# A change to a kernel

A Trainium2 kernel in Tile. Each change is traced through the code before it is run; then its result is given, and at the end why.

## The reference

~~~python
import math
import jax, jax.numpy as jnp
from jax import lax
import numpy as np
D_MODEL = 1024
BATCH = 1
SEQ = 512
DEPTH = 2
D_MIX = D_MODEL
D_A = D_MIX // 2
D_B = D_MIX - D_A
G_A = 8
DG_A = D_A // G_A
H_B = 8
DH_B = D_B // H_B
CHUNK = 128
Q_BLOCK = 128
PROJ_COLS = 2 * D_A + 3 * D_B
PEER_HEADS = 8
PEER_DK = 128
PEER_HALF = PEER_DK // 2
N_KEYS = 128
N_EXPERTS = N_KEYS * N_KEYS
PEER_TOPK = 16
PEER_TOK_BLOCK = 128
EPS = 1e-6
kernel_name = "hybrid_gmlp_stickbreak_peer_adaln"
def rms_norm(x, g):
    xf = x.astype(jnp.float32)
    y = xf * lax.rsqrt(jnp.mean(xf * xf, axis=-1, keepdims=True) + EPS)
    return (y * g.astype(jnp.float32)).astype(x.dtype)
def group_rms_norm(x, g, n_groups):
    shp = x.shape
    xg = x.reshape(shp[:-1] + (n_groups, shp[-1] // n_groups))
    xf = xg.astype(jnp.float32)
    y = xf * lax.rsqrt(jnp.mean(xf * xf, axis=-1, keepdims=True) + EPS)
    y = y.reshape(shp) * g.astype(jnp.float32)
    return y.astype(x.dtype)
def chunked_gmlp(u, v, w_s, b_s):
    B, T, _ = v.shape
    nc = T // CHUNK
    vg = v.reshape(B, nc, CHUNK, G_A, DG_A).astype(jnp.float32)
    mu = jnp.mean(vg, axis=-1, keepdims=True)
    var = jnp.mean(jnp.square(vg - mu), axis=-1, keepdims=True)
    vn = ((vg - mu) * lax.rsqrt(var + EPS)).astype(v.dtype)
    w_causal = jnp.tril(w_s)
    s = jnp.einsum("gts,bnsgd->bntgd", w_causal, vn)
    s = s + jnp.transpose(b_s)[None, None, :, :, None]
    return u * s.reshape(B, T, D_A)
def stick_breaking_attention(q, k, v):
    B, H, T, d = q.shape
    scale = 1.0 / math.sqrt(d)
    outs = []
    for i in range(T // Q_BLOCK):
        t0 = i * Q_BLOCK
        kend = t0 + Q_BLOCK
        qb = q[:, :, t0:kend]
        kb = k[:, :, :kend]
        vb = v[:, :, :kend]
        z = jnp.einsum("bhtd,bhsd->bhts", qb, kb).astype(jnp.float32) * scale
        t_idx = t0 + jnp.arange(Q_BLOCK)[:, None]
        s_idx = jnp.arange(kend)[None, :]
        mask = s_idx < t_idx
        log1m = jnp.where(mask, jax.nn.log_sigmoid(-z), 0.0)
        tail = lax.cumsum(log1m, axis=3, reverse=True) - log1m
        a = jnp.where(mask, jnp.exp(jax.nn.log_sigmoid(z) + tail), 0.0)
        outs.append(jnp.einsum("bhts,bhsd->bhtd", a.astype(v.dtype), vb))
    return jnp.concatenate(outs, axis=2)
def peer_layer(h, w_q, k1, k2, u_tab, v_tab):
    B, T, D = h.shape
    q = jnp.einsum("btd,dk->btk", h, w_q).reshape(B, T, PEER_HEADS, PEER_DK)
    q1, q2 = q[..., :PEER_HALF], q[..., PEER_HALF:]
    s1 = jnp.einsum("bthd,nd->bthn", q1, k1)
    s2 = jnp.einsum("bthd,nd->bthn", q2, k2)
    v1, i1 = lax.top_k(s1, PEER_TOPK)
    v2, i2 = lax.top_k(s2, PEER_TOPK)
    cand = (v1[..., :, None] + v2[..., None, :]).reshape(B, T, PEER_HEADS, PEER_TOPK * PEER_TOPK)
    cidx = (i1[..., :, None] * N_KEYS + i2[..., None, :]).reshape(B, T, PEER_HEADS, PEER_TOPK * PEER_TOPK)
    sc, pos = lax.top_k(cand, PEER_TOPK)
    eidx = jnp.take_along_axis(cidx, pos, axis=-1)
    g = jax.nn.softmax(sc.astype(jnp.float32), axis=-1).astype(h.dtype)
    n_blk = (B * T) // PEER_TOK_BLOCK
    HK = PEER_HEADS * PEER_TOPK
    h_blk = h.reshape(n_blk, PEER_TOK_BLOCK, D)
    idx_blk = eidx.reshape(n_blk, PEER_TOK_BLOCK, HK)
    g_blk = g.reshape(n_blk, PEER_TOK_BLOCK, HK)
    def eval_block(args):
        hb, ib, gb = args
        ue = jnp.take(u_tab, ib, axis=0)
        act = jax.nn.gelu(jnp.einsum("tkd,td->tk", ue, hb))
        ve = jnp.take(v_tab, ib, axis=0)
        return jnp.einsum("tk,tkd->td", gb * act, ve)
    y = lax.map(eval_block, (h_blk, idx_blk, g_blk))
    return y.reshape(B, T, D)
def setup_inputs(seed: int = 0) -> dict:
    key = jax.random.key(seed)
    ks = jax.random.split(key, 20)
    f = jnp.float32
    L = DEPTH
    x = jax.random.normal(ks[0], (BATCH, SEQ, D_MODEL), f)
    c = jax.random.normal(ks[1], (BATCH, D_MODEL), f)
    ada_w = jax.random.normal(ks[2], (L, D_MODEL, 6 * D_MODEL), f) * (0.5 * D_MODEL ** -0.5)
    ada_b = jax.random.normal(ks[3], (L, 6 * D_MODEL), f) * 0.02
    norm1_g = 1.0 + 0.02 * jax.random.normal(ks[4], (L, D_MODEL), f)
    norm2_g = 1.0 + 0.02 * jax.random.normal(ks[5], (L, D_MODEL), f)
    w_in = jax.random.normal(ks[6], (L, D_MODEL, PROJ_COLS), f) * D_MODEL ** -0.5
    sgu_w = jax.random.normal(ks[7], (L, G_A, CHUNK, CHUNK), f) * CHUNK ** -0.5
    sgu_b = 1.0 + 0.02 * jax.random.normal(ks[8], (L, G_A, CHUNK), f)
    out_norm_a = 1.0 + 0.02 * jax.random.normal(ks[9], (L, D_A), f)
    out_norm_b = 1.0 + 0.02 * jax.random.normal(ks[10], (L, D_B), f)
    w_out = jax.random.normal(ks[11], (L, D_MIX, D_MODEL), f) * D_MIX ** -0.5
    peer_wq = jax.random.normal(ks[12], (L, D_MODEL, PEER_HEADS * PEER_DK), f) * D_MODEL ** -0.5
    peer_k1 = jax.random.normal(ks[13], (L, N_KEYS, PEER_HALF), f) * PEER_HALF ** -0.5
    peer_k2 = jax.random.normal(ks[14], (L, N_KEYS, PEER_HALF), f) * PEER_HALF ** -0.5
    peer_u = jax.random.normal(ks[15], (L, N_EXPERTS, D_MODEL), f) * D_MODEL ** -0.5
    peer_v = jax.random.normal(ks[16], (L, N_EXPERTS, D_MODEL), f) * PEER_HEADS ** -0.5
    final_g = 1.0 + 0.02 * jax.random.normal(ks[17], (D_MODEL,), f)
    return {"x": x, "c": c, "ada_w": ada_w, "ada_b": ada_b, "norm1_g": norm1_g,
            "norm2_g": norm2_g, "w_in": w_in, "sgu_w": sgu_w, "sgu_b": sgu_b,
            "out_norm_a": out_norm_a, "out_norm_b": out_norm_b, "w_out": w_out,
            "peer_wq": peer_wq, "peer_k1": peer_k1, "peer_k2": peer_k2,
            "peer_u": peer_u, "peer_v": peer_v, "final_g": final_g}
def reference(x, c, ada_w, ada_b, norm1_g, norm2_g, w_in, sgu_w, sgu_b,
              out_norm_a, out_norm_b, w_out, peer_wq, peer_k1, peer_k2,
              peer_u, peer_v, final_g):
    B, T, D = x.shape
    c_act = jax.nn.silu(c)
    for l in range(DEPTH):
        mod = jnp.einsum("bd,de->be", c_act, ada_w[l]) + ada_b[l]
        sh1, sc1, gt1, sh2, sc2, gt2 = [m[:, None, :] for m in jnp.split(mod, 6, axis=-1)]
        h = rms_norm(x, norm1_g[l]) * (1.0 + sc1) + sh1
        proj = jnp.einsum("btd,dc->btc", h, w_in[l])
        u_a = jax.nn.gelu(proj[..., :D_A])
        v_a = jax.nn.gelu(proj[..., D_A:2 * D_A])
        q_b = proj[..., 2 * D_A:2 * D_A + D_B]
        k_b = proj[..., 2 * D_A + D_B:2 * D_A + 2 * D_B]
        v_b = proj[..., 2 * D_A + 2 * D_B:]
        y_a = chunked_gmlp(u_a, v_a, sgu_w[l], sgu_b[l])
        to_heads = lambda z: z.reshape(B, T, H_B, DH_B).transpose(0, 2, 1, 3)
        y_b = stick_breaking_attention(to_heads(q_b), to_heads(k_b), to_heads(v_b))
        y_b = y_b.transpose(0, 2, 1, 3).reshape(B, T, D_B)
        y_mix = jnp.concatenate([group_rms_norm(y_a, out_norm_a[l], G_A),
                                 group_rms_norm(y_b, out_norm_b[l], H_B)], axis=-1)
        x = x + gt1 * jnp.einsum("btc,cd->btd", y_mix, w_out[l])
        h2 = rms_norm(x, norm2_g[l]) * (1.0 + sc2) + sh2
        x = x + gt2 * peer_layer(h2, peer_wq[l], peer_k1[l], peer_k2[l], peer_u[l], peer_v[l])
    return rms_norm(x, final_g)
_drawn_inputs = setup_inputs
def setup_inputs(seed=0):
    import zlib
    import numpy as np
    out = dict(_drawn_inputs(seed))
    spreads = {}
    factors = {'norm1_g': 4.634,
     'norm2_g': 4.761,
     'sgu_b': 8.0,
     'out_norm_a': 6.804,
     'out_norm_b': 6.781,
     'final_g': 2.866}
    for name, (base, spread) in spreads.items():
        noise = np.random.default_rng([zlib.crc32(name.encode()), seed]).standard_normal(out[name].shape)
        drawn = base * np.exp(spread * noise) if base else spread * noise
        out[name] = __import__('jax').numpy.asarray(drawn.astype(out[name].dtype))
    for name, factor in factors.items():
        out[name] = (out[name] * factor).astype(out[name].dtype)
    return out
~~~

## The kernel

This version passes the check below. Parts that the changes do not touch are left out, as marked.

~~~python
from collections import deque
from contextlib import ExitStack
import concourse.bass as bass
import concourse.tile as tile
from concourse import mybir
from concourse._compat import with_exitstack
from concourse.masks import make_identity
F32 = mybir.dt.float32
F32R = mybir.dt.float32r
# ... lines 10 to 15 stand in the diff
PSUM = bass.MemoryType.PSUM
DRAM = bass.MemoryType.DRAM
P = 128
L = 2
NC = 8
T = 512
# ... lines 22 to 28 stand in the diff
STARTS = [sum(ROWS[:i]) for i in range(16)]
NCAND = sum(ROWS)
PROJ = ["va"] * 4 + ["u"] * 4 + ["vb"] * 4 + ["q", "k"] * 4
class Stream:
    def __init__(self, nc, raw, part, entries, dma_ahead, prep_ahead):
        self.nc, self.raw, self.part = nc, raw, part
        self.src, self.loaded, self.ready = deque(entries), deque(), deque()
        self.da, self.pa = dma_ahead, prep_ahead
    def _load(self):
        kind, ap = self.src.popleft()
        r = self.raw.tile([P, 1024], F32, tag="raw", name="raw")
        self.nc.sync.dma_start(r, ap)
        self.loaded.append((kind, r))
    def _prep(self):
        kind, r = self.loaded.popleft()
        pool = self.part[kind]
        hi = pool.tile([P, 1024], F32R, tag=f"{kind}hi", name=f"{kind}hi")
        lo = pool.tile([P, 1024], F32R, tag=f"{kind}lo", name=f"{kind}lo")
        self.nc.scalar.activation(hi, r, AF.Copy)
        self.nc.vector.tensor_sub(lo, r, hi.bitcast(F32))
        self.ready.append((hi, lo))
    def fill(self):
        while self.src and len(self.loaded) < self.da:
            self._load()
        while self.loaded and len(self.ready) < self.pa and self.loaded[0][0] in self.part:
# ... lines 54 to 56 left out
    def get(self):
        if not self.ready:
            if not self.loaded:
                self._load()
            self._prep()
        t = self.ready.popleft()
        self.fill()
        return t
@with_exitstack
def tile_trunk(ctx, tc, a, dbg=None):
    nc = tc.nc
    V, S, G, PE = nc.vector, nc.scalar, nc.gpsimd, nc.tensor
    def dump(name, t):
        if dbg is not None and name in dbg:
            nc.sync.dma_start(dbg[name], t)
    const = ctx.enter_context(tc.tile_pool(name="const", bufs=1))
    keep = ctx.enter_context(tc.tile_pool(name="keep", bufs=1))
    rawp = ctx.enter_context(tc.tile_pool(name="rawp", bufs=5))
    wp = ctx.enter_context(tc.tile_pool(name="wp", bufs=3))
    dram = ctx.enter_context(tc.tile_pool(name="dram", bufs=1, space=DRAM))
    ones = const.tile([P, P], F32, name="ones")
    G.memset(ones, 1.0)
    negones = const.tile([P, P], F32, name="negones")
    G.memset(negones, -1.0)
    negtri = const.tile([P, P], F32, name="negtri")
    G.affine_select(out=negtri, in_=negones, pattern=[[-1, P]], compare_op=ALU.is_ge, fill=0.0, base=0, channel_multiplier=1)
    blk = const.tile([P, P], F32, name="blk")
    G.memset(blk, 0.0)
    G.memset(blk[0:64, 0:64], 1.0)
    G.memset(blk[64:128, 64:128], 1.0)
    eps = const.tile([P, 1], F32, name="eps")
# ... lines 88 to 93 stand in the diff
    G.memset(hide, -1.0e30)
    G.affine_select(out=hide, in_=hide, pattern=[[-1, P]], compare_op=ALU.is_ge, fill=0.0, base=0, channel_multiplier=1)
    ioT = const.tile([P, NK, 16], F16, name="ioT")
    G.iota(ioT, pattern=[[1, NK], [0, 16]], base=0, channel_multiplier=0, allow_small_or_imprecise_dtypes=True)
    xT = keep.tile([P, NC, T], F32, name="xT")
    for c in range(NC):
        nc.scalar.dma_start(xT[:, c, :], a["xT"][:, c, :])
    gv = keep.tile([P, 5, NC], F32, name="gv")
    nc.gpsimd.dma_start(gv, a["gv"])
    ong = keep.tile([P, L, NC], F32, name="ong")
    nc.gpsimd.dma_start(ong, a["ong"])
    adab = keep.tile([P, L, 48], F32, name="adab")
    nc.gpsimd.dma_start(adab, a["ada_b"])
    ca = keep.tile([P, NC], F32, name="ca")
    nc.gpsimd.dma_start(ca, a["cT"])
    t1 = keep.tile([P, NC], F32, name="t1")
    S.activation(t1, ca, AF.Exp, scale=-1.0)
# ... lines 111 to 113 left out
    mod = [keep.tile([P, 48], F32, name=f"mod{l}") for l in range(L)]
    svec = [keep.tile([P, 2, NC], F32, name=f"svec{l}") for l in range(L)]
    hhi = keep.tile([P, NC, T], F32R, name="hhi")
    hlo = keep.tile([P, NC, T], F32R, name="hlo")
    hhi32 = hhi.bitcast(F32)
    def ada(l, s, adp, psum, tag):
        acc = adp.tile([P, 1024], F32, tag="acc", name="acc", bufs=1)
        for c in range(NC):
            r = adp.tile([P, 1024], F32, tag="adaw", name="adaw")
            nc.sync.dma_start(r, a["ada_w"][l, s, c])
            if c == 0:
                V.tensor_scalar_mul(acc, r, ca[:, 0:1])
            else:
                V.scalar_tensor_tensor(acc, r, ca[:, c : c + 1], acc, ALU.mult, ALU.add)
            yield 1.2
        ps = psum.tile([P, T], F32, tag=tag, name="adaps")
        for c in range(NC):
            PE.matmul(ps[:, c : c + 1], acc[:, c * P : (c + 1) * P], ones[:, 0:1], start=True, stop=True)
        V.tensor_add(mod[l][:, s * 8 : s * 8 + 8], ps[:, 0:8], adab[:, l, s * 8 : s * 8 + 8])
        if s in (1, 4):
            k = s // 3
            V.scalar_tensor_tensor(svec[l][:, k, :], mod[l][:, s * 8 : s * 8 + 8], 1.0, gv[:, 2 * k + l, :], ALU.add, ALU.mult)
        yield 0.3
    def run(gen):
        for _ in gen:
            pass
    def rstd_of(x3, tmp, psum, tag):
        ps = psum.tile([P, T], F32, tag=tag, name="ssq")
        for k in range(NC // 2):
            sq = [tmp.tile([P, T], F32, tag="sq", name="sq", bufs=4) for _ in range(2)]
            for j in range(2):
                S.activation(sq[j], x3[:, 2 * k + j, :], AF.Square)
            V.tensor_add(sq[0], sq[0], sq[1])
            PE.matmul(ps, ones, sq[0], start=(k == 0), stop=(k == NC // 2 - 1))
        ln = tmp.tile([P, T], F32, tag="rln", name="rln", bufs=1)
        S.activation(ln, ps, AF.Ln, scale=1.0 / 1024.0, bias=eps)
        r = tmp.tile([P, T], F32, tag="rstd", name="rstd", bufs=1)
        S.activation(r, ln, AF.Exp, scale=-0.5)
        return r
    def modulated(l, k, tmp, psum, tag):
        r = rstd_of(xT, tmp, psum, tag)
        for c in range(NC):
            h = tmp.tile([P, T], F32, tag="hpre", name="hpre", bufs=2)
            V.scalar_tensor_tensor(h, xT[:, c, :], svec[l][:, k, c : c + 1], r, ALU.mult, ALU.mult)
# ... lines 158 to 168 stand in the diff
            tmp = st.enter_context(tc.tile_pool(name="mxt", bufs=2))
            pj = st.enter_context(tc.tile_pool(name="pj", bufs=4, space=PSUM))
            pz = st.enter_context(tc.tile_pool(name="pz", bufs=3, space=PSUM))
            py = st.enter_context(tc.tile_pool(name="py", bufs=1, space=PSUM))
            if l == 0:
                adp = st.enter_context(tc.tile_pool(name="adp", bufs=2))
                run(ada(0, 0, adp, pj, "pj"))
                run(ada(0, 1, adp, pj, "pj"))
                rest = [ada(0, s, adp, pj, "pj") for s in (2, 3, 4, 5)]
            else:
                rest = []
            def some_ada(n):
                for _ in range(n):
                    while rest and next(rest[0], None) is None:
                        rest.pop(0)
            wT = mx.tile([P, 8, P], F32, name="wT")
            nc.gpsimd.dma_start(wT, a["sgu_w"][l])
            G.affine_select(out=wT, in_=wT, pattern=[[0, 8], [1, P]], compare_op=ALU.is_ge, fill=0.0, base=0, channel_multiplier=-1)
            bT = mx.tile([P, 4, P], F32, name="bT")
            nc.gpsimd.dma_start(bT, a["sgu_b"][l])
            modulated(l, 0, tmp, pj, "pj")
            if l == 0:
                dump("hhi", hhi32)
# ... lines 192 to 196 left out
            def natural(dst, func):
                ps = [pj.tile([P, T], F32, tag="pj", name="pnat") for _ in range(4)]
                for pr in range(4):
                    w = ws.get()
                    for cc in range(2):
                        c = 2 * pr + cc
                        ww = slice(cc * T, (cc + 1) * T)
                        for tb in range(4):
                            tt = slice(tb * P, (tb + 1) * P)
                            PE.matmul(ps[tb], hhi[:, c, tt], w[0][:, ww], start=(c == 0), stop=False)
                            PE.matmul(ps[tb], hhi[:, c, tt], w[1][:, ww], start=False, stop=False)
                            PE.matmul(ps[tb], hlo[:, c, tt], w[0][:, ww], start=False, stop=(c == 7))
                            if tb % 2 == 1:
                                yield
                for tb in range(4):
                    S.activation(dst[:, tb, :], ps[tb], func)
            def block(dst, func, scale=1.0):
                w = ws.get()
# ... lines 215 to 278 left out
            UN = [[(3, 0), (2, P)], [(1, 0)], [(0, 0)]]
            def attn(j, ypair):
                units = [(2 * j + e, u) for e in range(2) for u in range(3)]
                state = {}
                def s1(k):
                    h, u = units[k]
                    rows = slice(64 * (h % 2), 64 * (h % 2) + 64)
# ... lines 286 to 297 left out
                def s2(k):
                    h, u = units[k]
                    z, pt, n = state[k]
                    for i, o in UN[u]:
                        w = T - P * i
                        PE.matmul(z[:, o : o + w], negtri, pt[:, o : o + w], start=False, stop=(i == 3), skip_group_check=True)
                        later = [(k2, i2, o2) for k2 in range(k - u, k + 1) for i2, o2 in UN[units[k2][1]] if i2 > i]
                        for q, (k2, i2, o2) in enumerate(later):
                            w2 = T - P * i2
                            PE.matmul(z[:, o + w - w2 : o + w], negones, state[k2][1][:, o2 : o2 + w2], start=False, stop=(q == len(later) - 1), skip_group_check=True)
                    at = tmp.tile([P, T], F32, tag="at", name="at", bufs=3)
                    S.activation(at[:, :n], z[:, :n], AF.Exp)
                    state[k] = (at, pt, n)
                def s3(k):
                    h, u = units[k]
                    at = state[k][0]
                    rows = slice(64 * (h % 2), 64 * (h % 2) + 64)
                    for i, o in UN[u]:
                        PE.matmul(ypair[rows, i * P :], vb[:, i, h * 64 : (h + 1) * 64], at[:, o : o + T - P * i], start=(i == 3), stop=(i == 0), skip_group_check=True)
                for k in range(8):
# ... lines 318 to 323 left out
                    yield
            def weave(main, side, n):
                for _ in main:
                    for _ in range(n):
                        next(side, None)
                run(side)
            def side(j):
                yield from gmlp(j)
                if j < 3:
                    yield from qk(j + 1)
            for j in range(4):
                ypair = py.tile([P, T], F32, tag="y", name="ypair")
                weave(attn(j, ypair), side(j), 2)
                S.activation(y[:, 4 + j, :], ypair, AF.Copy)
                group_rms(4 + j)
                some_ada(4)
            some_ada(99)
            if l == 0:
                dump("y", y)
            for c in range(NC):
                split_y(c)
            for d in range(NC):
                w = ws.get()
                ps = pj.tile([P, T], F32, tag="pj", name="pout")
                for c in range(NC):
                    mm3(ps, w, c, c, c == 0, c == NC - 1)
# ... lines 350 to 367 stand in the diff
                modulated(l, 1, tmp, psA, "A")
                for h in range(H):
                    w = ws.get()
                    ps = psA.tile([P, T], F32, tag="A", name="pq")
                    for c in range(NC):
# ... lines 373 to 384 stand in the diff
                            v, ix, row = tv[:, tb, h, b, :], ti[:, tb, h, b, :], ss[:, r, :]
                            V.max(v[:, 0:8], row)
                            V.max_index(ix[:, 0:8], v[:, 0:8], row)
# ... lines 388 to 393 stand in the diff
            with ExitStack() as s2:
                cs = s2.enter_context(tc.tile_pool(name="cs", bufs=1))
                tmp = s2.enter_context(tc.tile_pool(name="ct", bufs=1))
                oh = s2.enter_context(tc.tile_pool(name="oh", bufs=2))
                stg = s2.enter_context(tc.tile_pool(name="stg", bufs=2))
                psG = s2.enter_context(tc.tile_pool(name="psG", bufs=3, space=PSUM))
                psT = s2.enter_context(tc.tile_pool(name="psT", bufs=2, space=PSUM))
                stE = cs.tile([P, 16, P], F16, name="stE")
                dsE = cs.tile([P, 16, P], F16, name="dsE")
                ioJ = cs.tile([P, 16, P], F16, name="ioJ")
                for i in range(16):
                    G.memset(stE[:, i, :], float(STARTS[i]))
                    G.memset(dsE[:, i, :], float(STARTS[i] - STARTS[i - 1]) if i else 0.0)
                    G.memset(ioJ[:, i, :], float(i))
                idx = [None] * 4
                def tree(t, out):
                    for n in (8, 4, 2):
                        V.tensor_tensor(t[:, 0:n, :], t[:, 0:n, :], t[:, n : 2 * n, :], op=ALU.add)
                    V.tensor_tensor(out, t[:, 0, :], t[:, 1, :], op=ALU.add)
                def route(tb):
                    i1 = cs.tile([P, 16, 8], F16, tag="i1", name="i1")
                    i2 = cs.tile([P, 16, 8], F16, tag="i2", name="i2")
                    V.tensor_copy(i1, ti[:, tb, :, 0, :].rearrange("p h i -> p i h"))
                    V.tensor_copy(i2, ti[:, tb, :, 1, :].rearrange("p h i -> p i h"))
# ... lines 418 to 420 left out
                    cand = tmp.tile([P, 8, NCAND], F32, tag="cand", name="cand")
                    for i in range(8):
                        n = ROWS[i]
                        V.tensor_tensor(cand[:, :, STARTS[i] : STARTS[i] + n], tv[:, tb, :, 1, 0:n], tv[:, tb, :, 0, i : i + 1].to_broadcast([P, 8, n]), op=ALU.add)
                    V.tensor_tensor(cand[:, :, STARTS[8] :], tv[:, tb, :, 0, 8:16], tv[:, tb, :, 1, 0:1].to_broadcast([P, 8, 8]), op=ALU.add)
                    yield 2.0
                    sc = tmp.tile([P, 8, 16], F32, tag="sc2", name="sc2")
                    ps = tmp.tile([P, 8, 16], U32, tag="pos", name="pos")
                    for h in range(H):
# ... lines 430 to 435 left out
                        yield 0.6
                    ex = tmp.tile([P, 8, 16], F32, tag="ex", name="ex")
                    V.tensor_tensor(ex, sc, sc[:, :, 0:1].to_broadcast([P, 8, 16]), op=ALU.subtract)
                    S.activation(ex, ex, AF.Exp)
                    pf = tmp.tile([P, 1, P], F16, tag="pf", name="pf")
                    V.tensor_copy(pf[:, 0, :], ps.rearrange("p h k -> p (h k)"))
                    pk = tmp.tile([P, 4, P], F16, tag="pk", name="pk", bufs=2)
                    ge = tmp.tile([P, 16, P], F16, tag="ge", name="ge")
                    V.tensor_tensor(ge, pf.to_broadcast([P, 16, P]), stE, op=ALU.is_ge)
                    yield 1.5
                    pr = tmp.tile([P, 16, P], F16, tag="pr", name="pr")
                    k4 = lambda t: t.rearrange("p i (h k) -> p i h k", h=8)
                    bc = lambda t: t.unsqueeze(3).to_broadcast([P, 16, 8, 16])
                    V.tensor_tensor(k4(pr), k4(ge), bc(d1), op=ALU.mult)
                    yield 2.2
                    tree(pr, pk[:, 0, :])
                    yield 1.3
                    V.tensor_tensor(ge, ge, dsE, op=ALU.mult)
                    bb = tmp.tile([P, 1, P], F16, tag="bb", name="bb")
                    tree(ge, bb[:, 0, :])
                    V.tensor_sub(bb, pf, bb)
                    yield 2.6
                    V.tensor_tensor(ge, bb.to_broadcast([P, 16, P]), ioJ, op=ALU.is_equal)
                    V.tensor_tensor(k4(pr), k4(ge), bc(i2), op=ALU.mult)
# ... lines 460 to 465 stand in the diff
                    V.tensor_tensor(ex, ex, sm.unsqueeze(2).to_broadcast([P, 8, 16]), op=ALU.mult)
# ... lines 467 to 472 stand in the diff
                        nc.sync.dma_start(dbg["pk"][tb], pk)
                    pt = psT.tile([P, 4, P], F32, tag="T", name="pt")
                    for k in range(4):
                        PE.matmul(pt[:, k, :], pk[:, k, :], ident, start=True, stop=True)
                    it = cs.tile([P, 4, P], F16, tag="it", name="it", bufs=2)
                    S.activation(it, pt, AF.Copy)
                    idx[tb] = it
                    yield 1.0
                def build(tb):
                    for q in range(4):
                        sg = stg.tile([P, NK, 32], F32, tag="sg", name="sg")
                        for e in range(2):
                            tt = slice(q * 32 + e * 16, q * 32 + e * 16 + 16)
                            bc = lambda k: idx[tb][:, k : k + 1, tt].to_broadcast([P, NK, 16])
                            o1 = oh.tile([P, NK, 16], F16, tag="o1", name="o1")
                            o2 = oh.tile([P, NK, 16], F16, tag="o2", name="o2", bufs=1)
                            gh = oh.tile([P, NK, 16], F16, tag="gh", name="gh")
                            gl = oh.tile([P, NK, 16], F16, tag="gl", name="gl")
                            V.tensor_tensor(o1, ioT, bc(0), op=ALU.is_equal)
                            V.tensor_tensor(o2, ioT, bc(1), op=ALU.is_equal)
                            yield 2.2
                            V.tensor_tensor(gh, o2, bc(2), op=ALU.mult)
                            V.tensor_tensor(gl, o2, bc(3), op=ALU.mult)
                            yield 2.2
                            for t4 in range(4):
                                pg = psG.tile([P, 4, NK], F32, tag="G", name="pg")
                                for j in range(4):
                                    t = 4 * t4 + j
                                    PE.matmul(pg[:, j, :], gh[:, :, t], o1[:, :, t], start=True, stop=False)
                                    PE.matmul(pg[:, j, :], gl[:, :, t], o1[:, :, t], start=False, stop=True)
                                S.activation(sg[:, :, e * 16 + 4 * t4 : e * 16 + 4 * t4 + 4], pg.rearrange("p t i -> p i t"), AF.Copy, scale=1.0 / GSC)
# ... lines 504 to 597 stand in the diff
    with ExitStack() as st:
        tmp = st.enter_context(tc.tile_pool(name="ft", bufs=2))
        ps = st.enter_context(tc.tile_pool(name="fps", bufs=2, space=PSUM))
        r = rstd_of(xT, tmp, ps, "A")
        for c in range(NC):
            o = tmp.tile([P, T], F32, tag="o", name="o", bufs=3)
            V.scalar_tensor_tensor(o, xT[:, c, :], gv[:, 4, c : c + 1], r, ALU.mult, ALU.mult)
            nc.sync.dma_start(a["out"][:, c, :], o)
def layout(x, c, ada_w, ada_b, norm1_g, norm2_g, w_in, sgu_w, sgu_b, out_norm_a, out_norm_b, w_out, peer_wq, peer_k1, peer_k2, peer_u, peer_v, final_g):
    import numpy as np
    A = lambda v: np.asarray(v)
    x, c, ada_w, ada_b, w_in, sgu_w, sgu_b, w_out, peer_wq = map(A, (x, c, ada_w, ada_b, w_in, sgu_w, sgu_b, w_out, peer_wq))
    cols = lambda v: A(v).reshape(NC, P).T
    r = {}
    r["xT"] = x[0].T.reshape(NC, P, T).transpose(1, 0, 2)
    r["cT"] = cols(c[0])
    r["gv"] = np.stack([cols(A(norm1_g)[0]), cols(A(norm1_g)[1]), cols(A(norm2_g)[0]), cols(A(norm2_g)[1]), cols(final_g)], axis=1)
    r["ong"] = np.stack([cols(np.concatenate([A(out_norm_a)[l], A(out_norm_b)[l]])) for l in range(L)], axis=1)
    r["ada_b"] = ada_b.reshape(L, 48, P).transpose(2, 0, 1)
    r["ada_w"] = ada_w.reshape(L, NC, P, 6, 1024).transpose(0, 3, 1, 2, 4)
    def blocks(w):
        n = w.shape[1] // P
        return w.reshape(NC, P, n, P).transpose(2, 1, 0, 3).reshape(n, P, 1024)
    def natural(w):
        return w.reshape(4, 2, P, T).transpose(0, 2, 1, 3).reshape(4, P, 1024)
    allw = []
    for l in range(L):
        w = w_in[l]
        q, k = blocks(w[:, 1024:1536]), blocks(w[:, 1536:2048])
        qk = np.stack([q, k], axis=1).reshape(8, P, 1024)
        allw.append(np.concatenate([natural(w[:, 512:1024]), blocks(w[:, 0:512]), natural(w[:, 2048:2560]), qk, blocks(w_out[l]), blocks(peer_wq[l])]))
    r["w_all"] = np.stack(allw)
    r["sgu_w"] = sgu_w.transpose(0, 3, 1, 2)
    r["sgu_b"] = np.repeat(sgu_b.reshape(L, 4, 2, P).transpose(0, 2, 1, 3), 64, axis=1)
# ... lines 632 to 638 stand in the diff
    from concourse.bass_utils import run_bass_kernel_spmd as _run
    arrays = layout(**inputs)
    nc = _bacc.Bacc("TRN2", target_bir_lowering=False, num_devices=1)
    aps = {k: nc.dram_tensor(f"in_{k}", v.shape, mybir.dt.from_np(v.dtype), kind="ExternalInput").ap() for k, v in arrays.items()}
    aps["out"] = nc.dram_tensor("out_y", (P, NC, T), F32, kind="ExternalOutput").ap()
    with tile.TileContext(nc) as tc:
        tile_trunk(tc, aps)
    r = _run(nc, [{f"in_{k}": v for k, v in arrays.items()}], core_ids=[0])
    y = r.results[0]["out_y"]
    return y.transpose(1, 0, 2).reshape(1024, T).T.reshape(1, T, 1024)
~~~

## The check

Each version is built for the chip and then run in the instruction-level simulator with its race detector on. The run must end, and the outputs must be finite and agree with the reference within bounds. A version can fail by a data race, a semaphore race, a deadlock, NaN or inf, wrong values, a read of memory that it has not written, or a refusal by the build. The simulator fills memory that was never written with NaN and refuses most reads of bytes that still belong to an earlier tile. Tile gives a tile its slot at its first write; tiles of one tag take their slots in the order in which the code first writes them, while other ready work may be reordered; a deadlock over slots is found when the kernel is built.

## Change 1, to the kernel above

~~~diff
--- before.py
+++ after.py
@@ -10,6 +10,7 @@
 F16 = mybir.dt.float16
 BF16 = mybir.dt.bfloat16
 U32 = mybir.dt.uint32
+I32 = mybir.dt.int32
 AF = mybir.ActivationFunctionType
 ALU = mybir.AluOpType
 AX = mybir.AxisListType
@@ -22,7 +23,8 @@
 H = 8
 NK = 128
 EPS = 1e-6
-PRE = 64
+PRE = 55
+TD = 384
 GSC = 8192.0
 NEG = -3.0e38
 ROWS = [16, 8, 5, 4, 3, 2, 2, 2] + [1] * 8
@@ -88,6 +90,8 @@
     G.memset(eps, EPS)
     ident = const.tile([P, P], F16, name="ident")
     make_identity(nc, ident)
+    ident32 = const.tile([P, P], F32, name="ident32")
+    make_identity(nc, ident32)
     identb = const.tile([P, P], BF16, name="identb")
     make_identity(nc, identb)
     hide = const.tile([P, P], BF16, name="hide")
@@ -158,11 +162,11 @@
             sh = mod[l][:, 24 * k + c : 24 * k + c + 1]
             S.activation(hhi[:, c, :], h, AF.Identity, bias=sh)
             V.scalar_tensor_tensor(hlo[:, c, :], h, sh, hhi32[:, c, :], ALU.add, ALU.subtract)
-    def mm3(ps, w, c, m, first, last):
+    def mm3(ps, w, c, m, first, last, n=T):
         sl = slice(c * P, (c + 1) * P)
-        PE.matmul(ps, w[0][:, sl], hhi[:, m, :], start=first, stop=False)
-        PE.matmul(ps, w[0][:, sl], hlo[:, m, :], start=False, stop=False)
-        PE.matmul(ps, w[1][:, sl], hhi[:, m, :], start=False, stop=last)
+        PE.matmul(ps, w[0][:, sl], hhi[:, m, :n], start=first, stop=False)
+        PE.matmul(ps, w[0][:, sl], hlo[:, m, :n], start=False, stop=False)
+        PE.matmul(ps, w[1][:, sl], hhi[:, m, :n], start=False, stop=last)
     def mixer(l, ws):
         with ExitStack() as st:
             mx = st.enter_context(tc.tile_pool(name="mx", bufs=1))
@@ -350,18 +354,47 @@
                 V.scalar_tensor_tensor(xT[:, d, :], ps, mod[l][:, 16 + d : 17 + d], xT[:, d, :], ALU.mult, ALU.add)
             if l == 0:
                 dump("x1", xT)
+    NEW = list(range(PRE, NK))
+    ORDER = []
+    for i in range(NK):
+        n_new = (i + 1) * len(NEW) // NK
+        k_new = sum(1 for b in ORDER if b >= PRE)
+        ORDER.append(NEW[k_new] if k_new < n_new else i - k_new)
     def peer(l, ws, part):
-        gd = [dram.tile([P, NK, 32], F32, name=f"gd{l}_{q}") for q in range(16)]
-        sp = dram.tile([PRE, P, T], F32, name=f"sp{l}")
-        with ExitStack() as st:
-            rk = st.enter_context(tc.tile_pool(name="rk", bufs=1))
+        gd = [dram.tile([P, NK, 32], F32, name=f"gd{l}_{q}") for q in range(TD // 32)]
+        sp = dram.tile([PRE, P, TD], F32, name=f"sp{l}")
+        with ExitStack() as outer:
+            rk = outer.enter_context(tc.tile_pool(name="rk", bufs=1))
+            hs = rk.tile([P, 1024], F32, name="hs")
+            eid = rk.tile([P, P], I32, name="eid")
+            gs = rk.tile([P, P], F32, name="gs")
+            with ExitStack() as st:
+                route_phase(l, ws, st, gd, sp, hs, eid, gs)
+            with ExitStack() as st:
+                dense_phase(l, ws, part, st, gd, sp, hs, eid, gs)
+        if l == 0:
+            dump("x2", xT)
+    def route_phase(l, ws, st, gd, sp, hs, eid, gs):
+            r1 = st.enter_context(tc.tile_pool(name="r1", bufs=1))
             psA = st.enter_context(tc.tile_pool(name="psA", bufs=2, space=PSUM))
-            tv = rk.tile([P, 4, 8, 2, 16], F32, name="tv")
-            ti = rk.tile([P, 4, 8, 2, 16], U32, name="ti")
-            kb = rk.tile([P, 256], F32, name="kb")
+            tv = r1.tile([P, 4, 8, 2, 16], F32, name="tv")
+            ti = r1.tile([P, 4, 8, 2, 16], U32, name="ti")
+            kb = r1.tile([P, 256], F32, name="kb")
             G.memset(kb, 0.0)
             nc.gpsimd.dma_start(kb[0:64, 0:P], a["k1T"][l])
             nc.gpsimd.dma_start(kb[64:128, P:256], a["k2T"][l])
+            prefilled = [0]
+            def prefill(pool):
+                b = prefilled[0]
+                prefilled[0] += 1
+                w = ws.get()
+                ps = psA.tile([P, T], F32, tag="A", name="pA")
+                for c in range(NC):
+                    mm3(ps[:, :TD], w, c, c, c == 0, c == NC - 1, TD)
+                    yield
+                ga = pool.tile([P, TD], F32, tag="ga", name="ga", bufs=3)
+                S.activation(ga, ps[:, :TD], AF.Gelu_apprx_tanh)
+                nc.scalar.dma_start(sp[b], ga)
             with ExitStack() as s1:
                 tmp = s1.enter_context(tc.tile_pool(name="rt", bufs=2))
                 psS = s1.enter_context(tc.tile_pool(name="psS", bufs=4, space=PSUM))
@@ -373,12 +406,12 @@
                         mm3(ps, w, c, c, c == 0, c == NC - 1)
                     qh = tmp.tile([P, T], F32, tag="qh", name="qh")
                     S.activation(qh, ps, AF.Copy)
-                    for t2 in range(2):
+                    for t2 in (1, 0):
                         sc = psS.tile([P, 2, 256], F32, tag="S", name="sc")
                         for j in range(2):
                             tb = 2 * t2 + j
                             PE.matmul(sc[:, j, :], qh[:, tb * P : (tb + 1) * P], kb, start=True, stop=True)
-                        ss = tmp.tile([P, 4, P], F32, tag="ss", name="ss", bufs=3)
+                        ss = tmp.tile([P, 4, P], F32, tag="ss", name="ss", bufs=4)
                         S.activation(ss, sc.rearrange("p a (b n) -> p (a b) n", b=2), AF.Copy)
                         for r in range(4):
                             tb, b = 2 * t2 + r // 2, r % 2
@@ -388,6 +421,16 @@
                             V.match_replace(row, v[:, 0:8], row, NEG)
                             V.max(v[:, 8:16], row)
                             V.max_index(ix[:, 8:16], v[:, 8:16], row)
+                    if h == 0:
+                        for half in range(2):
+                            ph = psS.tile([P, 4, P], F32, tag="S", name="ph")
+                            for c in range(4):
+                                m = 4 * half + c
+                                PE.matmul(ph[:, c, :], hhi32[:, m, TD:], ident32, start=True, stop=False)
+                                PE.matmul(ph[:, c, :], hlo.bitcast(F32)[:, m, TD:], ident32, start=False, stop=True)
+                            S.activation(hs[:, half * T : (half + 1) * T], ph, AF.Copy)
+                    if h % 2 == 1:
+                        run(prefill(tmp))
             if l == 0:
                 dump("tv", tv)
                 dump("ti", ti)
@@ -460,6 +503,8 @@
                     yield 3.3
                     tree(pr, pk[:, 1, :])
                     yield 1.3
+                    if tb == 3:
+                        V.scalar_tensor_tensor(eid, pk[:, 0, :], 128.0, pk[:, 1, :], ALU.mult, ALU.add)
                     sm = tmp.tile([P, 8], F32, tag="sm", name="sm")
                     V.tensor_reduce(sm, ex, axis=AX.X, op=ALU.add)
                     V.reciprocal(sm, sm)
@@ -467,6 +512,10 @@
                     if l == 0 and dbg is not None and "gx" in dbg:
                         nc.sync.dma_start(dbg["gx"][tb], ex)
                     exf = ex.rearrange("p h k -> p (h k)")
+                    if tb == 3:
+                        V.tensor_copy(gs, exf)
+                        yield 0.5
+                        return
                     V.tensor_scalar_mul(pk[:, 2, :], exf, GSC)
                     V.scalar_tensor_tensor(pk[:, 3, :], exf, GSC, pk[:, 2, :], ALU.mult, ALU.subtract)
                     if l == 0 and dbg is not None and "pk" in dbg:
@@ -504,94 +553,156 @@
                                 yield 0.0
                         nc.scalar.dma_start(gd[tb * 4 + q], sg)
                 def routing():
+                    yield from route(3)
                     yield from route(0)
-                    for tb in range(4):
-                        if tb < 3:
+                    for tb in range(3):
+                        if tb < 2:
                             yield from route(tb + 1)
                         yield from build(tb)
-                TOTAL = 4 * 24.0 + 32 * 4.4
+                TOTAL = 4 * 22.0 + 24 * 4.4
                 bg = routing()
-                spent = 0.0
-                for b in range(PRE):
-                    w = ws.get()
-                    ps = psA.tile([P, T], F32, tag="A", name="pA")
-                    for c in range(NC):
-                        mm3(ps, w, c, c, c == 0, c == NC - 1)
-                        if c % 2 == 1:
-                            want = TOTAL * (b + (c + 1) / 8) / PRE
-                            while spent < want:
-                                k = next(bg, None)
-                                if k is None:
-                                    break
-                                spent += k
-                    ga = tmp.tile([P, T], F32, tag="ga", name="ga", bufs=3)
-                    S.activation(ga, ps, AF.Gelu_apprx_tanh)
-                    nc.scalar.dma_start(sp[b], ga)
+                spent, first = 0.0, prefilled[0]
+                while prefilled[0] < PRE:
+                    for q, _ in enumerate(prefill(tmp)):
+                        want = TOTAL * (prefilled[0] - 1 - first + (q + 1) / 8) / (PRE - first)
+                        while spent < want:
+                            k = next(bg, None)
+                            if k is None:
+                                break
+                            spent += k
                 run(bg)
-        with ExitStack() as st:
-            vp = st.enter_context(tc.tile_pool(name="vp", bufs=4))
+    def dense_phase(l, ws, part, st, gd, sp, hs, eid, gs):
+            vp = st.enter_context(tc.tile_pool(name="vp", bufs=3))
             gp = st.enter_context(tc.tile_pool(name="gp", bufs=2))
             wk = st.enter_context(tc.tile_pool(name="wk", bufs=2))
-            pa = st.enter_context(tc.tile_pool(name="pa", bufs=3, space=PSUM))
-            pv = st.enter_context(tc.tile_pool(name="pv", bufs=4, space=PSUM))
+            rows = st.enter_context(tc.tile_pool(name="rows", bufs=5))
+            pa = st.enter_context(tc.tile_pool(name="pa", bufs=2, space=PSUM))
+            pv = st.enter_context(tc.tile_pool(name="pv", bufs=1, space=PSUM))
+            adp = st.enter_context(tc.tile_pool(name="adp2", bufs=2))
             part["v"] = vp
             ws.fill()
-            adp = st.enter_context(tc.tile_pool(name="adp2", bufs=2))
-            later = [ada(l + 1, s, adp, pa, "A") for s in range(6)] if l + 1 < L else []
-            def some_ada():
-                while later and next(later[0], None) is None:
-                    later.pop(0)
-            def ublock(g, j, gt):
-                b = 4 * g + j
+            ys = wk.tile([P, 1024], F32, name="ys", bufs=1)
+            dots = wk.tile([P, P], F32, name="dots", bufs=1)
+            wsp = wk.tile([P, P], F32, name="wsp", bufs=1)
+            junk = wk.tile([P, 1024], BF16, name="junk", bufs=1)
+            def gather(table, k):
+                r = rows.tile([P, 1024], F32, tag="rows", name="rows")
+                G.indirect_dma_start(out=r, out_offset=None, in_=table, in_offset=bass.IndirectOffsetOnAxis(ap=eid[:, k : k + 1], axis=0))
+                return r
+            def chosen():
+                NB = 4
+                n = P // NB
+                def u(k):
+                    r = gather(a[f"u{l}"], k)
+                    V.scalar_tensor_tensor(junk, r, 1.0, hs, ALU.mult, ALU.mult, accum_out=dots[:, k : k + 1])
+                def v(k):
+                    r = gather(a[f"v{l}"], k)
+                    if k == 0:
+                        V.tensor_scalar_mul(ys, r, wsp[:, 0:1])
+                    else:
+                        V.scalar_tensor_tensor(ys, r, wsp[:, k : k + 1], ys, ALU.mult, ALU.add)
+                for q in range(NB + 1):
+                    for j in range(n):
+                        if q < NB:
+                            u(q * n + j)
+                            yield 1.2
+                        if q > 0:
+                            v((q - 1) * n + j)
+                            yield 1.2
+                    if q < NB:
+                        sl = slice(q * n, (q + 1) * n)
+                        S.activation(wsp[:, sl], dots[:, sl], AF.Gelu_apprx_tanh)
+                        V.tensor_mul(wsp[:, sl], wsp[:, sl], gs[:, sl])
+            def background():
+                ch = chosen()
+                ad = [ada(l + 1, s, adp, pa, "A") for s in range(6)] if l + 1 < L else []
+                ad = (k for gen in ad for k in gen)
+                n = 0
+                for k in ch:
+                    yield k
+                    n += 1
+                    if n % 5 == 0:
+                        k2 = next(ad, None)
+                        if k2 is not None:
+                            yield k2
+                yield from ad
+            total = 256 * 1.2 + (48 * 1.2 + 1.8 if l + 1 < L else 0.0)
+            slots = NK + NK - PRE
+            bg = background()
+            prog = [0.0, 0.0]
+            def slot(f):
+                prog[0] += f
+                while prog[1] < total * prog[0] / slots:
+                    k = next(bg, None)
+                    if k is None:
+                        break
+                    prog[1] += k
+            gts = {}
+            def weights(b):
+                g, j = b // 4, b % 4
+                if (g, b < PRE) not in gts:
+                    gt = gp.tile([P, TD // 32, 4, 32], F32, tag="gp" if b < PRE else "gn", name="gt")
+                    for q in range(TD // 32):
+                        nc.sync.dma_start(gt[:, q], gd[q][:, 4 * g : 4 * g + 4, :])
+                    gts[g, b < PRE] = gt
+                ga = wk.tile([P, TD], F32, tag="ga", name="gar", bufs=3)
                 if b < PRE:
-                    ga = wk.tile([P, T], F32, tag="ga", name="gar", bufs=3)
                     nc.sync.dma_start(ga, sp[b])
                 else:
                     w = ws.get()
                     ps = pa.tile([P, T], F32, tag="A", name="pA2")
                     for c in range(NC):
-                        mm3(ps, w, c, c, c == 0, c == NC - 1)
-                    ga = wk.tile([P, T], F32, tag="ga", name="ga2", bufs=3)
-                    S.activation(ga, ps, AF.Gelu_apprx_tanh)
-                V.tensor_mul(ga.rearrange("p (q t) -> p q t", q=16), ga.rearrange("p (q t) -> p q t", q=16), gt[:, :, j, :])
-                whi = wk.tile([P, T], F32R, tag="whi", name="whi", bufs=8)
-                wlo = wk.tile([P, T], F32R, tag="wlo", name="wlo", bufs=8)
+                        mm3(ps[:, :TD], w, c, c, c == 0, c == NC - 1, TD)
+                        if c % 4 == 3:
+                            slot(0.5)
+                    S.activation(ga, ps[:, :TD], AF.Gelu_apprx_tanh)
+                g3 = ga.rearrange("p (q t) -> p q t", t=32)
+                V.tensor_mul(g3, g3, gts[g, b < PRE][:, :, j, :])
+                whi = wk.tile([P, TD], F32R, tag="whi", name="whi", bufs=3)
+                wlo = wk.tile([P, TD], F32R, tag="wlo", name="wlo", bufs=3)
                 S.activation(whi, ga, AF.Copy)
                 V.tensor_sub(wlo, ga, whi.bitcast(F32))
                 return whi, wlo
-            def vgroup(wt, vt):
-                for d in range(NC):
-                    ps = pv.tile([P, T], F32, tag="Y", name="pY")
-                    sl = slice(d * P, (d + 1) * P)
-                    for e in range(4):
-                        PE.matmul(ps, vt[e][0][:, sl], wt[e][0], start=(e == 0), stop=False)
-                        PE.matmul(ps, vt[e][0][:, sl], wt[e][1], start=False, stop=False)
-                        PE.matmul(ps, vt[e][1][:, sl], wt[e][0], start=False, stop=(e == 3))
-                    V.scalar_tensor_tensor(xT[:, d, :], ps, mod[l][:, 40 + d : 41 + d], xT[:, d, :], ALU.mult, ALU.add)
-                    some_ada()
-            prev = None
-            for g in range(NK // 4):
-                gt = gp.tile([P, 16, 4, 32], F32, tag="gt", name="gt")
-                for q in range(16):
-                    nc.sync.dma_start(gt[:, q], gd[q][:, 4 * g : 4 * g + 4, :])
-                cur = [ublock(g, j, gt) for j in range(4)]
-                if prev is not None:
-                    vgroup(prev, [ws.get() for _ in range(4)])
-                prev = cur
-            vgroup(prev, [ws.get() for _ in range(4)])
-            for gen in later:
-                run(gen)
+            yp = [[pv.tile([P, T], F32, name=f"y{tb}{e}") for e in range(2)] for tb in range(TD // P)]
+            nxt = weights(ORDER[0])
+            for i in range(NK):
+                cur = nxt
+                if i + 1 < NK:
+                    nxt = weights(ORDER[i + 1])
+                vt = ws.get()
+                for tb in range(TD // P):
+                    tt = slice(tb * P, (tb + 1) * P)
+                    for wq, vq in ((0, 0), (0, 1), (1, 0)):
+                        for e in range(2):
+                            PE.matmul(yp[tb][e], cur[wq][:, tt], vt[vq][:, e * T : (e + 1) * T], start=(i == 0 and wq + vq == 0), stop=(i == NK - 1 and wq == 1))
+                slot(1.0)
+            run(bg)
+            yn = []
+            for tb in range(TD // P):
+                y = rows.tile([P, 1024], F32, tag="rows", name="yn")
+                for e in range(2):
+                    S.activation(y[:, e * T : (e + 1) * T], yp[tb][e], AF.Copy)
+                yn.append(y)
+            yn.append(ys)
+            for c in range(NC):
+                ps = pa.tile([P, T], F32, tag="A", name="pT")
+                for tb in range(4):
+                    PE.matmul(ps[:, tb * P : (tb + 1) * P], yn[tb][:, c * P : (c + 1) * P], ident32, start=True, stop=True)
+                V.scalar_tensor_tensor(xT[:, c, :], ps, mod[l][:, 40 + c : 41 + c], xT[:, c, :], ALU.mult, ALU.add)
             del part["v"]
-        if l == 0:
-            dump("x2", xT)
     for l in range(L):
         part = {"w": wp}
-        entries = [("w", a["w_all"][l, k]) for k in range(36)] + [("w", a["ut"][l, b]) for b in range(PRE)]
-        for g in range(NK // 4 + 1):
-            if g < NK // 4 and 4 * g >= PRE:
-                entries += [("w", a["ut"][l, b]) for b in range(4 * g, 4 * g + 4)]
-            if g > 0:
-                entries += [("v", a["v"][l, b]) for b in range(4 * g - 4, 4 * g)]
+        entries = [("w", a["w_all"][l, k]) for k in range(28)]
+        for h in range(H):
+            entries.append(("w", a["w_all"][l, 28 + h]))
+            if h % 2 == 1:
+                entries.append(("w", a["ut"][l, h // 2]))
+        entries += [("w", a["ut"][l, b]) for b in range(H // 2, PRE)]
+        for i in range(NK + 1):
+            if i < NK and ORDER[i] >= PRE:
+                entries.append(("w", a["ut"][l, ORDER[i]]))
+            if i > 0:
+                entries.append(("v", a[f"v{l}"][ORDER[i - 1] * P : (ORDER[i - 1] + 1) * P, :]))
         ws = Stream(nc, rawp, part, entries, 4, 2)
         mixer(l, ws)
         peer(l, ws, part)
@@ -632,7 +743,9 @@
     r["k1T"] = A(peer_k1).transpose(0, 2, 1)
     r["k2T"] = A(peer_k2).transpose(0, 2, 1)
     r["ut"] = A(peer_u).reshape(L, NK, NK, NC, P).transpose(0, 1, 4, 3, 2).reshape(L, NK, P, 1024)
-    r["v"] = A(peer_v).reshape(L, NK, NK, 1024)
+    for l in range(L):
+        r[f"u{l}"] = A(peer_u)[l]
+        r[f"v{l}"] = A(peer_v)[l]
     return {k: np.ascontiguousarray(v) for k, v in r.items()}
 def kernel(**inputs):
     import concourse.bacc as _bacc
~~~

### Trace

1. The diff by hunk.
   - I32, PRE=55, TD=384 and const tile ident32 (512 B).
   - mm3 gains a token count n.
   - ORDER mixes stored and new blocks. `gd` shrinks to 12 tiles and `sp` to [55,128,384].
   - Pool rk now holds hs, eid and gs, and pool r1 is new. Prefill blocks run inside the ranking loop, the `t2` order is reversed, ss gets 4 slots, and ph is new on tag S.
   - Route 3 writes eid and gs. Builds cover tb 0..2.
   - The dense phase uses six PSUM tiles yp, indirect gathers on tag rows, and final transposes.
   - Stream entries and the u/v inputs are re-laid.

2. Does the stream order match the gets? Prefill runs at h=1,3,5,7 and takes ut 0,1,2,3, which the entries place after those heads. The later loop takes 4..54. ORDER: i=0 gives n_new=73//128=0, so block 0. i=1 gives 146//128=1, so block 55. At i=127, n_new=73 against k_new=72, so the last is block 127, and old blocks end at 54. `weights(ORDER[0])` takes nothing. Trip 0 takes ut55, then v0, and entries i=1 append exactly ut55, v0. Trip 127 takes only the last v, appended at i=128. The orders agree.

3. Can the stream's slots lock? One item taken plus two ready makes three, with 3 slots in wp and in vp. Raw holds at most four loaded in five slots. Before `part["v"] = vp`, fill stops at a v in front, and the gets of that phase are all w. No cycle arises.

4. PSUM banks. Ranking: psA 2 + psS 4 = 6. Routing: 2+3+2 = 7. Dense: pa 2 + yp 6 = 8, exactly the eight banks of 2 KiB. Could ada's tile in pa lock against a half-filled `ps`? `slot(0.5)` advances about 0.9 units (366.6/201/2), and an ada slice needs eight steps before one tile, read in the same step. Two such tiles within one block do not occur, so two slots suffice.

5. Accumulation in yp. The start flag is true only for i=0 with (0,0), once per tile. Passes (0,1) and (1,0) add. Stop falls at i=127 with wq=1, the last pass. Each yp owns a bank, so ada and mm3 starts clear nothing there; the Trainium skill's PSUM page limits a clear to the output's own bank. In ph, each column group of two matmuls ends before the next start, so clearing bits of finished columns loses no data.

6. SBUF, dense phase, in bytes. const: 2048+4+256+512+256+256+4096 = 7428. keep: 49152+160+64+384+64+384+128 = 50336. rawp 20480, wp 24576, rk 5120 bring it to 107940. vp 24576; gp 4×6144 = 24576; wk 4096+512+512+2048+13824 = 20992; rows 20480; adp2 12288. The total is 210852. The usable size per the Trainium skill's SBUF page is about 208 KiB, so about 2,000 remain.

7. SBUF, routing phase. 107940 + r1 (4096+4096+1024) = 117156. cs: 12288 + i1, i2, d1 at 256 each + it 2048 = 15104, giving 132260. ct: cand 8×50×4 = 1600, sc2/pos/ex 1536, pf and bb 512, pk 2048, ge and pr 8192, sm 32, ga 4608: 18528, giving 150788. oh: 28672. stg: 32768. The total is 212228, so about 600 remain. Rounding small tiles adds tens of bytes. Lines 418-420 and 430-435 are left out; d1 is already counted, and any other tile there cannot be judged. The printed lines fit.

8. Is eid right? `tree(pr, pk[:, 1, :])` precedes `V.scalar_tensor_tensor(eid, pk[:, 0, :], 128.0, pk[:, 1, :]...)`. The maximum is 127·128+127 = 16383, exact in the fp32 ALU and inside the table's rows. Its columns are (h k), the order of `exf`. gs is copied after ex has been multiplied by the reciprocal, so the gates are normalised. idx[3] stays None, and `range(3)` never reads it.

9. The `it` slots: route 0 and 1 fill both, build(0) reads the first, and route 2 reuses it only after that. Route 3 returns before it writes one.

10. Block 3's activations. `ph` is hhi32 and hlo for tokens 384..511 times ident32, summed, so tokens lie on partitions and hs column half·512+c·128 is feature 128m. Is the copy legal with `hs[:, half * T : (half + 1) * T]` as [128,512] and ph as [128,4,128]? Both are 512 contiguous fp32 elements per partition in the same order; the Trainium skill states no equal-rank rule. The values are right, and a builder shape check remains a small risk.

11. The gathers. `u(k)` writes row eid[:,k], then multiplies by hs with accum_out into fp32 dots; the BF16 junk is never read. For q=1, v(0..31) read wsp[:, 0:32], written after u(31). At q=4, v(96..127) use the last slice. Every wsp column is written before use. ys is first written at k=0. Indirect DMA on GpSimd is the legal engine.

12. Dense weights. gd is [i2, i1, 32] and gt[:, q] takes i1 = 4g..4g+3, with expert = 128·i1+i2 and b = i1. For PRE=55, group 13 splits b=54 and b=55 into separate keys and tags gp and gn. `g3` is [128,12,32] and matches the slice. Prefill wrote 384 columns of sp[b] for b 0..54, all of those read. DRAM tiles are tracked, so the reads wait.

13. The end. `run(bg)` finishes ys and the next mod. yn holds three rows slots of five; ys stays in wk. Each transpose yields [features, tokens], filling all 512 columns of pT before the fused multiply with mod 40+c. whi and wlo hold cur and nxt, two of three slots.

14. The weighing. No fault follows from the printed lines. The riskiest new access is the gather through eid, closed by the exact index of step 8. The tightest margin is the about 600 bytes of step 7, then the ranks of step 10. A refusal by the build is the likeliest way to fail; the forecast is that the version passes.

Verdict before the run: it passes the check (chance of passing: 80 in 100).

### Result

The version passed the check.

## Why change 1 passed

A near version gave wrong values:

~~~text
output 0 (1, 512, 1024): relative error 3.174e-01 (under 2e-2 is asked for); farthest at (0, 477, 25): 15.33209228515625 for -0.08274899423122406
~~~

From that version to this one:

~~~diff
--- before.py
+++ after.py
@@ -693,5 +693,10 @@
     for l in range(L):
         part = {"w": wp}
-        entries = [("w", a["w_all"][l, k]) for k in range(36)] + [("w", a["ut"][l, b]) for b in range(PRE)]
+        entries = [("w", a["w_all"][l, k]) for k in range(28)]
+        for h in range(H):
+            entries.append(("w", a["w_all"][l, 28 + h]))
+            if h % 2 == 1:
+                entries.append(("w", a["ut"][l, h // 2]))
+        entries += [("w", a["ut"][l, b]) for b in range(H // 2, PRE)]
         for i in range(NK + 1):
             if i < NK and ORDER[i] >= PRE:
~~~

The easiest place to break is the order of weights in `Stream`. `get()` pops whatever stands next in the queue and never says which block it wants, and the blocks of both users are queued as kind "w". The change puts `run(prefill(tmp))` after heads 1, 3, 5 and 7, so an expert block is taken between query blocks. The new loop appends `a["ut"][l, h // 2]` after exactly those heads, and the rest starts at `H // 2`, that is 4.

The near version keeps all 36 `w_all` entries before the first `ut`. Counting its gets: prefill 0 takes `w_all` 30, head 2 takes 31, head 3 takes 32, prefill 1 takes 33, heads 4 and 5 take 34 and 35, prefill 2 takes `ut` 0, heads 6 and 7 take `ut` 1 and 2, prefill 3 takes `ut` 3. Both orders hold 40 items there, so they agree again from that point. Six heads route by wrong weights and `sp` 0 to 2 hold wrong activations. Every tile is a written [128, 1024] tile of one kind, so nothing stalls and the values stay finite. That fits the message: relative error 3.174e-01, farthest at token 477, among tokens 384 to 511 whose gathers follow `eid`. The rule comes from the code.

On a chip. No chip run of this version is shown, and a pass in the simulator leaves that open.

The trace in hindsight. Step 2 decided it. It matched the gets of the ranking loop with the entries, giving `ut` 0 to 3 after heads 1, 3, 5 and 7, then 4 to 54, and carried the match through `ORDER`. The recount gives the same 210852 and 212228 bytes, 366.6 background units over 201 slots, and 50 candidates. Step 7 rested partly on left-out lines and on a guess of tens of bytes for rounding. The pass settles that the build finds space in its margin of about 600 bytes, and that it takes the copy of `ph` into `hs` which step 10 left open. Step 14 named the gather through `eid` as the riskiest access; the near version shows that the queue order, closed in step 2, was a real one.

To carry over. When a change moves a consumer of a shared first-in, first-out weight stream into another loop, list the gets in execution order and match them one by one with the queued entries. Equal totals and equal tile shapes hide a swap.
